# A change to a kernel

A Trainium2 kernel in Tile. Each change is traced through the code before it is run; then its result is given, and at the end why.

## The inputs

From the reference program:

~~~python
D_MODEL = 1024
BATCH = 1
SEQ = 256
DEPTH = 2
D_FF = 2816
EPS = 1e-6
FOURIER_GROUPS = 8
FOURIER_GROUP_DIM = 128
FOURIER_WIDTH = FOURIER_GROUPS * FOURIER_GROUP_DIM
DIL_PAIRS = ((128, 1), (512, 4), (2048, 16))
DIL_HEADS_PER_GROUP = 2
DIL_HEAD_DIM = 64
DIL_HEADS = DIL_HEADS_PER_GROUP * len(DIL_PAIRS)
DIL_WIDTH = DIL_HEADS * DIL_HEAD_DIM
DIL_OUT_WIDTH = DIL_HEADS_PER_GROUP * DIL_HEAD_DIM
DIFF_HEADS = 4
DIFF_HEAD_DIM = 64
DIFF_QK_WIDTH = DIFF_HEADS * 2 * DIFF_HEAD_DIM
DIFF_V_DIM = 2 * DIFF_HEAD_DIM
DIFF_V_WIDTH = DIFF_HEADS * DIFF_V_DIM
SUBLN_EPS = 1e-5
Q_BLOCK = 128
IN_WIDTH = FOURIER_WIDTH + 3 * DIL_WIDTH + 2 * DIFF_QK_WIDTH + DIFF_V_WIDTH
N_BRANCHES = 3
NUM_BUCKETS = 32
MAX_DISTANCE = 1024
N_BIAS_HEADS = DIL_HEADS + DIFF_HEADS
NEG_INF = -1e30
DEPTH_2 = 1
MOBA_HEADS = 8
MOBA_HEAD_DIM = 128
MOBA_WIDTH = MOBA_HEADS * MOBA_HEAD_DIM
MOBA_BLOCK = 256
MOBA_TOPK = 3
MOBA_QCHUNK = 32
ROPE_DIM = MOBA_HEAD_DIM // 4
ROPE_THETA = 500000.0
def setup_inputs(seed=0):
    out = dict(first_inputs(seed))
    for name, value in second_inputs(seed + 1).items():
        if name != "x":
            out[name + "_2"] = value
    return out
def setup_inputs(seed=0):
    import zlib
    import numpy as np
    out = dict(_drawn_inputs(seed))
    spreads = {}
    factors = {}
    for name, (base, spread) in spreads.items():
        noise = np.random.default_rng([zlib.crc32(name.encode()), seed]).standard_normal(out[name].shape)
        drawn = base * np.exp(spread * noise) if base else spread * noise
        out[name] = jnp.asarray(drawn.astype(out[name].dtype))
    for name, factor in factors.items():
        out[name] = (out[name] * factor).astype(out[name].dtype)
    return out
~~~

## The kernel

This version passes the check below. Parts that the changes do not touch are left out, as marked.

~~~python
import math
import numpy as np
import concourse.bacc as bacc
import concourse.bass as bass
import concourse.tile as tile
from concourse import mybir
from concourse.bass_utils import run_bass_kernel_spmd
FT = mybir.dt.float32
FR = mybir.dt.float32r
BF = mybir.dt.bfloat16
I32 = mybir.dt.int32
AF = mybir.ActivationFunctionType
OP = mybir.AluOpType
AX = mybir.AxisListType
PSUM = bass.MemoryType.PSUM
S, D, L = 256, 1024, 2
# ... lines 17 to 21 left out
def ks(w, lo, hi, c0, c1):
    return [(w, k, c0, c1) for k in range(lo, hi)]
# ... lines 24 to 35 left out
    tiles = [(d, k, 512 * n, 512 * n + 512) for n in range(2) for k in range(22)]
# ... lines 37 to 75 left out
def width(chunk):
    return sum(c1 - c0 for _, _, c0, c1 in chunk)
# ... lines 78 to 124 left out
def layout(a):
    o = {}
    parts = []
    for ch in dense_chunks():
        rows = [a[w][l][128 * k:128 * k + 128, c0:c1] for (w, l), k, c0, c1 in ch]
        parts.append(np.concatenate(rows, 1).ravel())
# ... lines 131 to 161 left out
def build(tc, I, out):
    nc = tc.nc
    I = {k[2:]: v for k, v in I.items()}
    V, A, T, G, SP = nc.vector, nc.scalar, nc.tensor, nc.gpsimd, nc.sync
# ... lines 166 to 169 left out
    def rep(ap, n, axis):
        dims = [list(d) for d in ap.ap]
        dims.insert(axis, [0, n])
# ... lines 173 to 184 left out
    ident, gains = head[:, :128], head[:, 128:].rearrange("p (a b) -> p a b", a=6)
# ... lines 186 to 199 left out
    class Stream:
# ... lines 201 to 211 left out
        def load(self, parts=1):
            while self.raw and self.d < len(self.ch):
                ap, w = self.ch[self.d]
                self.T[self.d], r = self.place()
                for i in range(parts):
                    sl = slice(w // parts * i, w // parts * (i + 1))
# ... lines 218 to 232 left out
        def rows(self, srcs):
            _, r = self.place()
# ... lines 235 to 237 left out
        def convert(self):
# ... lines 239 to 243 left out
            hi, lo = both[:, :1024], both[:, 1024:]
            r = r[:, h * w:h * w + w]
            A.activation(hi[:, :w], r, AF.Copy)
            V.tensor_tensor(lo[:, :w], r, hi[:, :w], OP.subtract)
            self.C[self.c] = (hi, lo)
# ... lines 249 to 258 left out
        def start(self):
            self.load(2)
            load_x(512, D)
            for _ in range(RAW - 1):
# ... lines 263 to 282 left out
    def split(hi, lo, src, scale=None):
        if scale is None:
            A.activation(hi, src, AF.Copy)
            V.tensor_tensor(lo, src, hi, OP.subtract)
        else:
            A.activation(hi, src, AF.Copy, scale=scale)
            V.scalar_tensor_tensor(lo, src, scale, hi, op0=OP.mult, op1=OP.subtract)
    def prod(ps, xh, xl, wh, wl, start, stop_):
        T.matmul(ps, lhsT=xh, rhs=wh, start=start, stop=False)
        T.matmul(ps, lhsT=xh, rhs=wl, start=False, stop=False)
        T.matmul(ps, lhsT=xl, rhs=wh, start=False, stop=stop_)
    def mm_tok(ps, X, klist, w, last, mid=None):
        n = len(klist) // 2
        for h in range(2):
            wh, wl = get()
            for t in range(2):
                sl = slice(128 * t, 128 * t + 128)
                for i, k in enumerate(klist[h * n:h * n + n]):
                    prod(ps[t][:, :w], X[0][:, k, sl], X[1][:, k, sl], wh[:, w * i:w * i + w], wl[:, w * i:w * i + w],
# ... lines 302 to 304 left out
    def wide(p, X, lo=0, hi=8):
        wh, wl = get()
        for i, k in enumerate(range(lo, hi)):
            w = slice(128 * i, 128 * i + 128)
            prod(p, wh[:, w], wl[:, w], X[0][:, k], X[1][:, k], k == 0, k == 7)
    def rms_power(o, ss, scale, eps):
        V.tensor_scalar(o, ss, scale, eps, op0=OP.mult, op1=OP.add)
# ... lines 312 to 329 left out
    jk = enter("junk", 1)
    stp = enter("stat", 5)
# ... lines 332 to 336 left out
    def bank(name="mm"):
        return psA.tile([128, 512], FT, name=name, tag="mm")
    def tbank(name="tp"):
        return psT.tile([128, 512], FT, name=name, tag="tp")
# ... lines 341 to 345 left out
    def side_steps():
# ... lines 347 to 356 left out
        yield
        p = tbank()
# ... lines 359 to 363 left out
        yield
        tiles = {}
# ... lines 366 to 372 left out
        for _ in range(3):
            yield
        for s in range(12):
            acc = ad1.tile([128, 512], FT, name="ada_acc", tag="acc")
            for k in range(8):
# ... lines 378 to 383 left out
                yield
            p = tbank()
            if s < 4:
# ... lines 387 to 389 left out
                sl = slice(4 * (s % 2), 4 * (s % 2) + 4)
                V.tensor_tensor(ada["cols"][:, s // 2, sl], p[:, :4], bc[:, s // 2, sl], OP.add)
            else:
                row = ad1.tile([1, 512], FT, name="ada_row", tag="row")
                sl = slice(512 * (s % 2), 512 * (s % 2) + 512)
# ... lines 395 to 398 left out
            yield
    def new_xt():
        return (xtp[0].tile([128, 8, S], FR, name="xth"), xtp[0].tile([128, 8, S], FR, name="xtl"))
    def turned(src, k, n=2):
        p = tbank()
        for i in range(n):
            for t in range(2):
                T.transpose(p[:, 256 * i + 128 * t:256 * i + 128 * t + 128],
                            src[:, t, 128 * (k + i):128 * (k + i) + 128], ident)
        return p
    def make_xt(X, src, half, gcol=None, after=None):
        for k in (4 * half, 4 * half + 2):
            p = turned(src, k)
            if gcol is None:
                split(two(X[0], k), two(X[1], k), p)
            else:
                for i in range(2):
                    split(X[0][:, k + i], X[1][:, k + i], p[:, 256 * i:256 * i + 256],
# ... lines 417 to 419 left out
    def sumsq(ss, src, half):
        for t in range(2):
            junk = jk.tile([128, 512], BF, name="junk")
            A.activation(junk, src[:, t, 512 * half:512 * half + 512], AF.Square,
                         accum_out=ss[:, 2 * half + t:2 * half + t + 1])
    def rms_of(ss, eps, name="rstd", pre=None):
        r = sm.tile([128, 2], FT, name=name)
        V.tensor_tensor(r, ss[:, 0:2], ss[:, 2:4], OP.add)
        if pre is not None:
            for _ in range(2):
# ... lines 430 to 432 left out
    class Norm:
        def __init__(self, gcol):
            self.g = gcol
            self.X = new_xt()
            self.ss = sm.tile([128, 4], FT, name="ss")
        def half(self, h, squares=True):
            make_xt(self.X, x, h, self.g, None if squares else st.convert)
            self.done = squares
            if squares:
                sumsq(self.ss, x, h)
        def rest(self):
            if not self.done:
                sumsq(self.ss, x, 0)
            self.half(1)
            self.r = rms_of(self.ss, 1e-6)
    def ffn(norm, following):
        X = norm.X
        with pool("ffn", 1) as fp, pool("ffw", 2) as fw:
# ... lines 451 to 456 left out
            for j in range(6):
                w = 512 if j < 5 else 256
                pg = [bank("g") for _ in range(2)]
# ... lines 460 to 463 left out
                def step(ps, lo, n):
                    mm_tok(ps, X, range(lo, lo + n), w, 7)
                if j == 0:
                    step(pg, 0, 4)
                    norm.rest()
                    pu = [bank("u") for _ in range(2)]
# ... lines 470 to 472 left out
                    step(pu, 4, 4)
                elif j < 5:
                    step(pg, 0, 4)
                    turn(*pend)
                    step(pg, 4, 4)
                    silu()
                    pu = [bank("u") for _ in range(2)]
                    step(pu, 0, 4)
                    step(pu, 4, 4)
                else:
                    step(pg, 0, 8)
                    turn(*pend)
                    silu()
                    pu = [bank("u") for _ in range(2)]
                    step(pu, 0, 8)
                h = fw.tile([128, 2, 512], FT, name="h")
                for t in range(2):
                    V.scalar_tensor_tensor(h[:, t, :w], pu[t][:, :w], norm.r[:, t:t + 1], s[:, t, :w],
                                           op0=OP.mult, op1=OP.mult)
                pend = (j, w, h)
            nxt = following()
            tiles = [(n, k) for n in range(2) for k in range(22)]
            for c in range(22):
                n, k = tiles[2 * c]
                if k == 0:
                    ps = [bank("d") for _ in range(2)]
                wh, wl = get()
                for t in range(2):
                    sl = slice(128 * t, 128 * t + 128)
                    for i in range(2):
                        w = slice(512 * i, 512 * i + 512)
                        prod(ps[t], hT[0][:, k + i, sl], hT[1][:, k + i, sl], wh[:, w], wl[:, w],
                             k + i == 0, k + i == 21)
                if k == 20:
                    sl = slice(512 * n, 512 * n + 512)
                    for t in range(2):
                        V.scalar_tensor_tensor(x[:, t, sl], ps[t], 0.5, x[:, t, sl], op0=OP.mult, op1=OP.add)
                if c == 1:
                    turn(*pend)
                if c == 14:
                    nxt.half(0)
            return nxt
    class Steps:
        def __init__(self, units):
            self.todo, self.live = list(units), []
        def step(self):
            if self.todo:
                self.live.append(self.todo.pop(0))
            for u in list(self.live):
                if next(u, "end") == "end":
                    self.live.remove(u)
            return bool(self.todo or self.live)
        def finish(self):
            while self.step():
                pass
            st.steps = None
    def mixer(l, norm, next_gain):
        X = norm.X
        lam_init = 0.8 - 0.6 * math.exp(-0.3 * l)
        mp = enter("mx", 1)
        qk = mp.tile([128, 14, S], FT, name="qk")
        bias_t = mp.tile([128, 4096], FT, name="bias", tag="bm")
        bias = bias_t[:, :3840].rearrange("p (a b) -> p a b", a=10)
        G.dma_start(bias, bass.AP(tensor=tables.tensor, offset=tables.offset + 127,
                                  ap=[[5119, 128], [512, 10], [1, 384]]))
        yaT = (mp.tile([128, 8, S], FR, name="yah"), mp.tile([128, 8, S], FR, name="yal"))
        rb = mp.tile([128, S], FT, name="rbc")
        lv = mp.tile([128, 4, 64], FT, name="lam_v")
        G.dma_start(lv, bass.AP(tensor=I["lam"].tensor, offset=I["lam"].offset + 256 * l,
                                ap=[[0, 128], [64, 4], [1, 64]]))
        sg = mp.tile([128, 1], FT, name="subln")
        G.dma_start(sg, I["subln"][:, l])
        fo = enter("fourier", 1)
        fw = enter("fouw", 2)
        dsr = fo.tile([128, 2, 256], FT, name="dft_s")
        G.dma_start(dsr, I["dft_seq"])
        dcr = fo.tile([128, 256], FT, name="dft_c")
        G.dma_start(dcr, I["dft_ch"])
        ds_ = (fo.tile([128, 2, 256], FR, name="dsh"), fo.tile([128, 2, 256], FR, name="dsl"))
        dc_ = (fo.tile([128, 256], FR, name="dch"), fo.tile([128, 256], FR, name="dcl"))
# ... lines 553 to 559 stand in the diff
        def row_rstd(dg):
            p = tbank()
            for t in range(2):
                T.matmul(p[:, 128 * t:128 * t + 128], lhsT=ones, rhs=dg[:, t], start=True, stop=True)
            A.activation(rb, p[:, :S], AF.Copy)
        ps = [[bank("a") for _ in range(2)] for _ in range(2)]
        for h in range(2):
            for n in range(2):
                mm_tok(ps[n], X, chunk4(h), 512, 7)
                if h == 0 and n == 0:
                    dg = after_first()
                if h == 1:
                    for t in range(2):
                        sl = slice(512 * n, 512 * n + 512)
                        split(ain[0][:, t, sl], ain[1][:, t, sl], ps[n][t], norm.r[:, t:t + 1])
                    if n == 0:
                        row_rstd(dg)
                        split(ds_[0], ds_[1], dsr)
                        split(dc_[0], dc_[1], dcr)
        def fourier_a(g2):
            p = bank("fou")
            for i in range(2):
                g = 2 * g2 + i
                for t in range(2):
                    prod(p[:, 256 * i:256 * i + 256], ain[0][:, t, 128 * g:128 * g + 128],
                         ain[1][:, t, 128 * g:128 * g + 128], ds_[0][:, t], ds_[1][:, t], t == 0, t == 1)
            r = (fw.tile([128, 2, 256], FR, name="frh"), fw.tile([128, 2, 256], FR, name="frl"))
            split(two(r[0], 0), two(r[1], 0), p)
            return r
        def fourier_b(g2, r):
            pc = bank("fou")[:, :260].rearrange("p (a b) -> p a b", a=2)
            psn = bank("fou")[:, :256].rearrange("p (a b) -> p a b", a=2)
            prod(pc, dc_[0][:, :128], dc_[1][:, :128], r[0][:, :, :130], r[1][:, :, :130], True, True)
            prod(psn, dc_[0][:, 128:], dc_[1][:, 128:], r[0][:, :, 128:], r[1][:, :, 128:], True, True)
            sn = fo.tile([128, 2, 127], FT, name="fsn")
            A.activation(sn, psn[:, :, 1:128], AF.Copy)
            y = fo.tile([128, 2, 256], FT, name="fy")
            V.tensor_copy(y[:, :, 0:129:128], pc[:, :, 0:129:128])
            V.tensor_tensor(y[:, :, 1:128], pc[:, :, 1:128], sn, OP.subtract)
            V.tensor_tensor(y[:, :, 255:128:-1], pc[:, :, 1:128], sn, OP.add)
            split(yaT[0][:, 2 * g2:2 * g2 + 2], yaT[1][:, 2 * g2:2 * g2 + 2], y)
        r = None
        for g in range(0, 14, 2):
            p = bank("qk")
            for i in range(2):
                wide(p[:, 256 * i:256 * i + 256], X)
            for i in range(2):
                isq = g + i < 3 or 6 <= g + i < 10
                V.scalar_tensor_tensor(qk[:, g + i], p[:, 256 * i:256 * i + 256], 0.125 if isq else 1.0, rb,
                                       op0=OP.mult, op1=OP.mult)
            f = g // 2
            if f < 5:
                nr = fourier_a(f) if f < 4 else None
                if r is not None:
                    fourier_b(f - 1, r)
                r = nr
        leave("fouw", "fourier")
        vp = enter("mv", 1)
        aw = enter("attw", 3)
        a1 = enter("att1", 2)
        zb = enter("zb", 1)
        vc = vp.tile([128, 2, 512], FT, name="vc")
        vb = vp.tile([128, 2, 384], FT, name="vb")
        ybT = (vp.tile([128, 1, S], FR, name="ybh"), vp.tile([128, 1, S], FR, name="ybl"))
        ycT = (vp.tile([128, 4, S], FR, name="ych"), vp.tile([128, 4, S], FR, name="ycl"))
        ybn = vp.tile([128, 2, 128], FT, name="ybn")
        z = vp.tile([128, 2, 2 * D + 512], FT, name="z")
        lam = vp.tile([128, 4], FT, name="lam")
        lp = a1.tile([128, 2, 64], FT, name="lamp", tag="pT")
        V.tensor_tensor(lp, lv[:, 0:2], lv[:, 2:4], OP.mult)
        V.tensor_reduce(lam[:, 0:2], lp, axis=AX.X, op=OP.add)
        A.activation(lam[:, 0:2], lam[:, 0:2], AF.Exp)
# ... lines 632 to 708 stand in the diff
            V.tensor_tensor(on, on, rep(ss, 128, 2), OP.mult)
            yield
            pt = tbank()
# ... lines 712 to 725 stand in the diff
            for h in range(2):
                mm_tok(ps, X, chunk4(h), w, 7)
            for t in range(2):
                A.activation(v[:, t], ps[t][:, :w], AF.Copy, scale=norm.r[:, t:t + 1])
        def gate(j, dst):
            bg = zb.tile([128, 512], FT, name="bg")
            G.dma_start(bg, bcast_row(I["b_gate"], 512, 3072 * l + 512 * j))
            ps = [bank("z") for _ in range(2)]
            for h in range(2):
                mm_tok(ps, X, chunk4(h), 512, 7)
            for t in range(2):
                V.scalar_tensor_tensor(dst[:, t], ps[t], norm.r[:, t:t + 1], bg, op0=OP.mult, op1=OP.add)
        def zs(i):
            return z[:, :, 512 * i:512 * i + 512]
        for i, j in enumerate((2, 3, 4, 5, 0)):
            gate(j, zs(i))
        att.finish()
        def sigmoid(i):
            A.activation(zs(i), zs(i), AF.Sigmoid)
        sigmoid(2)
        M_t = mp.tile([128, 2, 8, S], FR, name="mrg", tag="bm")
        M = (M_t[:, 0], M_t[:, 1])
        m = mp.tile([128, 2, D], FT, name="m", tag="qk")
        def gated(ps, zz, n, first):
            for t in range(2):
                mm = m[:, t, 512 * n:512 * n + 512]
                if first:
                    V.tensor_tensor(mm, ps[t], zz[:, t], OP.mult)
                else:
                    V.tensor_tensor(zz[:, t], ps[t], zz[:, t], OP.mult)
                    V.tensor_tensor(mm, mm, zz[:, t], OP.add)
        for n in range(2):
            ps = [bank("yc") for _ in range(2)]
            mm_tok(ps, ycT, chunk4(0), 512, 3, mid=lambda: sigmoid((3, 1)[n]))
            gated(ps, zs(2 + n), n, True)
        sigmoid(0)
        for n in range(2):
            ps = [bank("yb") for _ in range(2)]
            wh, wl = get()
            for t in range(2):
                sl = slice(128 * t, 128 * t + 128)
                prod(ps[t], ybT[0][:, 0, sl], ybT[1][:, 0, sl], wh[:, :512], wl[:, :512], True, True)
            gated(ps, zs(n), n, False)
        sigmoid(4)
        for n in range(2):
            if n:
                gate(1, zs(0))
                A.activation(zs(0), zs(0), AF.Sigmoid)
            ps = [bank("ya") for _ in range(2)]
            for h in range(2):
                mm_tok(ps, yaT, chunk4(h), 512, 7)
                if n == 1 and h == 0:
                    make_xt(M, m, 0)
            gated(ps, zs(0 if n else 4), n, False)
        nxt = Norm(next_gain)
        ps = [[bank("o") for _ in range(2)] for _ in range(2)]
        for h in range(2):
            for n in range(2):
                mm_tok(ps[n], M, chunk4(h), 512, 7,
                       mid=(lambda: nxt.half(0)) if h and n else None)
                if h == 0 and n == 0:
                    make_xt(M, m, 1)
                if h == 1:
                    sl = slice(512 * n, 512 * n + 512)
                    for t in range(2):
                        V.tensor_tensor(x[:, t, sl], ps[n][t], x[:, t, sl], OP.add)
        leave("zb", "att1", "attw", "mv", "mx")
        return nxt
    class FinalNorm:
        def __init__(self):
            self.gg = gg = enter("gg", 1, side="right")
            self.gex = gg.tile([128, 12, 128], FR, name="gex")
            self.gmask = gg.tile([128, 7, 128], I32, name="gmask")
            self.gwt = gg.tile([17, 512], FT, name="gwt")
            p = enter("sec", 1, side="right")
            self.gf = p.tile([128, D], FT, name="gf")
            n1 = p.tile([128, 8], FT, name="n1")
            gxr = p.tile([128, 12, 128], FT, name="gxr")
            for t, src in ((self.gf, bcast_row(I["g_final"], D)), (n1, I["norm1"]), (gxr, I["gla_exp"]),
                           (self.gmask, I["gla_mask"]), (self.gwt, I["gla_gate"])):
# ... lines 806 to 808 left out
            self.ss = p.tile([128, 4], FT, name="ssx")
            self.sg = p.tile([128, 4], FT, name="ssg")
            self.A1 = p.tile([128, 8], FT, name="A1")
        def half(self, h):
            sl = slice(512 * h, 512 * h + 512)
            for t in range(2):
                V.tensor_tensor(self.xg[:, t, sl], x[:, t, sl], self.gf[:, sl], OP.mult)
            sumsq(self.ss, x, h)
# ... lines 817 to 819 left out
        def rest(self):
            self.half(1)
            V.scalar_tensor_tensor(self.A1, ada["cols"][:, 1], 1.0, self.n1, op0=OP.add, op1=OP.mult)
            ss, sg = self.ss, self.sg
            V.tensor_tensor(ss[:, 0:2], ss[:, 0:2], ss[:, 2:4], OP.add)
            V.tensor_scalar(ss[:, 2:4], ss[:, 0:2], 1e-5 / D, 1e-11, op0=OP.mult, op1=OP.add)
            V.tensor_tensor(sg[:, 0:2], sg[:, 0:2], sg[:, 2:4], OP.add)
            V.scalar_tensor_tensor(sg[:, 0:2], sg[:, 0:2], 1.0 / D, ss[:, 2:4], op0=OP.mult, op1=OP.add)
            G.tensor_tensor(sg[:, 0:2], sg[:, 0:2], mhalf[:, :2], op=OP.pow)
            rms_power(ss[:, 0:2], ss[:, 0:2], 1.0 / D, 1e-6)
            return ss[:, 0:2], sg[:, 0:2]
    def second_mixer(norm):
# ... lines 832 to 839 left out
        X = new_xt()
        lw = MB.tile([128, 8, S], FT, name="lw", tag="mv")
        def h1(half):
            sl = slice(512 * half, 512 * half + 512)
            V.tensor_scalar(xs[:, 0, sl], xg[:, 0, sl], rr[:, 0:1], None, op0=OP.mult)
            A.activation(xs[:, 1, sl], xg[:, 1, sl], AF.Copy, scale=rr[:, 1:2])
            for k in range(4 * half, 4 * half + 4, 2):
                p = turned(xs, k)
                for i in range(k, k + 2):
                    pi = p[:, 256 * (i - k):256 * (i - k) + 256]
                    A.activation(X[0][:, i], pi, AF.Identity, scale=A1[:, i:i + 1], bias=B1[:, i:i + 1])
                    V.tensor_scalar(lw[:, i], pi, A1[:, i:i + 1], B1[:, i:i + 1], op0=OP.mult, op1=OP.add)
                    V.tensor_tensor(X[1][:, i], lw[:, i], X[0][:, i], OP.subtract)
# ... lines 853 to 862 left out
        def rotate(ps, dst, n):
            nat = nt.tile([128, 2, 512], FT, name="nat")
            for t in range(2):
                A.activation(nat[:, t], ps[t], AF.Copy)
# ... lines 867 to 878 left out
        def turn():
            while pend:
                nat, dst, n = pend.pop(0)
                for c in (0, 2):
                    p = turned(nat, c)
                    A.activation(two(dst, 4 * n + c), p, AF.Copy)
        ps = [[bank("q") for _ in range(2)] for _ in range(2)]
        for h in range(2):
            for n in range(2):
                mm_tok(ps[n], X, chunk4(h), 512, 7)
# ... lines 889 to 899 left out
        def moba_unit(h):
            p = bank("msc")
# ... lines 902 to 907 left out
            f = stp.tile([128, 8], FT, name="mf")
            V.tensor_reduce(f[:, 0:1], e[:, 0:128], axis=AX.X, op=OP.max, negate=True)
            V.tensor_reduce(f[:, 1:2], e[:, 128:384], axis=AX.X, op=OP.max, negate=True)
            V.tensor_scalar(f[:, 0:2], f[:, 0:2], sc, None, op0=OP.mult)
            yield
            A.activation(e[:, 0:128], e[:, 0:128], AF.Exp, scale=sc, bias=f[:, 0:1], accum_out=f[:, 2:3])
            A.activation(e[:, 128:384], e[:, 128:384], AF.Exp, scale=sc, bias=f[:, 1:2], accum_out=f[:, 3:4])
            V.reciprocal(f[:, 4:6], f[:, 2:4])
            yield
            pt = tbank()
            for i in range(3):
                T.transpose(pt[:, 128 * i:128 * i + 128], e[:, 128 * i:128 * i + 128], ident)
            pT = mw.tile([128, 3, 128], FT, name="mpT")
            A.activation(pT.rearrange("p a b -> p (a b)"), pt[:, :384], AF.Copy)
            yield
            po = bank("mpv")
            hs = slice(128 * h, 128 * h + 128)
            T.matmul(po[:, 0:128], lhsT=pT[:, 0], rhs=mv[:, 0, hs], start=True, stop=True)
            for i in range(2):
                T.matmul(po[:, 128:256], lhsT=pT[:, 1 + i], rhs=mv[:, i, hs], start=i == 0, stop=i == 1)
            for t in range(2):
                V.tensor_scalar(oa[:, t, hs], po[:, 128 * t:128 * t + 128], f[:, 4 + t:5 + t], None, op0=OP.mult)
        att = Steps([moba_unit(h) for h in range(8)])
        for dst in (kT, mv):
            for n in range(2):
                ps = [bank("kv") for _ in range(2)]
                for h in range(2):
                    mm_tok(ps, X, chunk4(h), 512, 7)
                    if h == 0:
                        turn()
                    if dst is mv and n == 0 and h == 0:
                        st.steps = att
                if dst is kT:
                    rotate(ps, kT, n)
                else:
                    for t in range(2):
                        A.activation(mv[:, t, 512 * n:512 * n + 512], ps[t], AF.Copy)
# ... lines 945 to 950 left out
        for g in range(0, 8, 2):
            p = bank("gqk")
            for i in range(2):
                wide(p[:, 256 * i:256 * i + 256], X)
            hh = g % 4
            A.activation(QK[:, hh:hh + 2, 1 if g < 4 else 0], p.rearrange("p (a b) -> p a b", a=2), AF.Copy,
                         scale=sc if g < 4 else 1.0)
        p = bank("glow")
        for h in range(2):
            wide(p[:, :S], X, 4 * h, 4 * h + 4)
        V.tensor_copy(gl[0:16], p[0:16, :S])
        lsw = enter("lsw", 1)
        def forget():
            mn = lsw.tile([128, 2, 512], FT, name="lsmin")
            ab = lsw.tile([128, 2, 512], FT, name="lsabs")
            for t in range(2):
                pz = bank("gz")
# ... lines 968 to 970 left out
            yield
            A.activation(ab, ab, AF.Exp)
            A.activation(ab, ab, AF.Ln, bias=1.0)
            yield
# ... lines 975 to 979 left out
        for n in range(2):
            ps = [bank("gv") for _ in range(2)]
            for h in range(2):
                mm_tok(ps, X, chunk4(h), 512, 7)
# ... lines 984 to 986 left out
            for t in range(2):
                A.activation(gv[:, t, 512 * n:512 * n + 512], ps[t], AF.Copy)
        leave("lsw")
        att.finish()
# ... lines 991 to 1000 left out
        def gla_unit(h, t):
            tok = slice(128 * t, 128 * t + 128)
            E = gw.tile([128, 8, 128], FT, name="gE")
            for half in range(2):
                p = bank("gex")
# ... lines 1006 to 1009 left out
                A.activation(E[:, 4 * half:4 * half + 4].rearrange("p a b -> p (a b)"), p, AF.Exp)
# ... lines 1011 to 1020 left out
            yield
            Sc = gw.tile([128, 2, 128], FT, name="gS")
            p = [bank("gp"), bank("gp")]
# ... lines 1024 to 1027 left out
            if t == 1:
                px = tbank()
                T.matmul(px[:, 0:128], lhsT=cross[h], rhs=E[:, 7], start=True, stop=True)
                A.activation(Sc[:, 1], px[:, 0:128], AF.Copy)
            V.tensor_tensor(Sc[:, 0], p[0][:, 0:128], ident, OP.mult)
# ... lines 1033 to 1035 left out
            yield
            vs = slice(256 * h, 256 * h + 256)
            po = bank("go")
            T.matmul(po[:, :256], lhsT=Sc[:, 0], rhs=gv[:, t, vs], start=True, stop=t == 0)
            if t == 1:
                T.matmul(po[:, :256], lhsT=Sc[:, 1], rhs=gv[:, 0, vs], start=False, stop=True)
            A.activation(ob[:, t, vs], po[:, :256], AF.Copy)
            junk = jk.tile([128, 512], BF, name="junk")
            A.activation(junk[:, :256], ob[:, t, vs], AF.Square, accum_out=obs[:, 4 * t + h:4 * t + h + 1])
        att = st.steps = Steps([gla_unit(h, t) for h in range(4) for t in range(2)])
        zb = enter("zb", 2)
        for j in range(6):
            ps = [bank("z") for _ in range(2)]
            for h in range(2):
                mm_tok(ps, X, chunk4(h), 512, 7)
            if j < 2:
                for t in range(2):
                    A.activation(gr[:, t, 512 * j:512 * j + 512], ps[t], AF.Copy)
# ... lines 1054 to 1058 left out
        att.finish()
# ... lines 1060 to 1064 left out
        for h in range(4):
            for t in range(2):
                vs = slice(256 * h, 256 * h + 256)
# ... lines 1068 to 1083 left out
        for n in range(2):
            for b, src in enumerate((oaT, obT)):
                ps = [bank("y") for _ in range(2)]
                for h in range(2):
# ... lines 1088 to 1092 left out
                    if n == 1 and b == 0 and h == 1:
                        router.bias()
# ... lines 1095 to 1097 left out
        ps = [[bank("o") for _ in range(2)] for _ in range(2)]
        router.place(z[:, :, D:], ob, m)
        st.more(p2, ("r2", "r3", "r0", "r1"))
        for h in range(2):
            for n in range(2):
# ... lines 1103 to 1106 left out
                if h == 1:
                    sl = slice(512 * n, 512 * n + 512)
# ... lines 1109 to 1122 left out
    class Router:
        def __init__(self):
# ... lines 1125 to 1156 left out
            self.ss = sm.tile([128, 4], FT, name="ss")
# ... lines 1158 to 1162 left out
        def bias(self):
            p = tbank()
# ... lines 1165 to 1173 left out
        def squares(self, n):
            sumsq(self.ss, x, n)
            if n:
                self.r = rms_of(self.ss, 1e-5)
        def turn(self, n):
            if n:
                self.p = [bank("logits") for _ in range(2)]
                self.partial(0)
            for t in range(2):
                p = tbank()
                for i in range(4):
                    T.transpose(p[:, 128 * i:128 * i + 128],
                                self.xa[:, t, 512 * n + 128 * i:512 * n + 128 * i + 128], ident)
                A.activation(self.hT[:, 4 * n:4 * n + 4, 128 * t:128 * t + 128],
                             p.rearrange("p (a b) -> p a b", a=4), AF.Copy)
# ... lines 1189 to 1195 left out
        def choose(self):
            lgt, sel, m8, pos, den, h2, hn = self.lgt, self.sel, self.m8, self.pos, self.den, self.h2, self.hn
            def normed(n):
                sl = slice(512 * n, 512 * n + 512)
                A.activation(hn[:, 1, sl], self.xa[:, 1, sl], AF.Copy, scale=self.r[:, 1:2])
# ... lines 1201 to 1203 left out
                for t in range(2):
                    A.activation(h2[0][:, t, sl], hn[:, t, sl], AF.Copy)
            def rest(n):
                sl = slice(512 * n, 512 * n + 512)
# ... lines 1208 to 1220 left out
            p = tbank()
# ... lines 1222 to 1230 left out
            p = tbank()
            for t in range(2):
                T.matmul(p[:, 0:NE], lhsT=ones, rhs=sel[:, t], start=t == 0, stop=t == 1)
            V.tensor_reduce(den[0:1, 0:1], p[0:1, 0:NE], axis=AX.X, op=OP.max)
# ... lines 1235 to 1239 left out
        def weigh(self):
            wgt, den = self.wgt, self.den
            for t in range(2):
                A.activation(wgt[:, t], self.lgt[:, t], AF.Exp, bias=self.nm[:, t:t + 1])
            V.tensor_tensor(wgt, wgt, self.sel, OP.mult)
            V.tensor_reduce(den[:, 0:2], wgt, axis=AX.X, op=OP.add)
            V.reciprocal(den[:, 2:4], den[:, 0:2])
# ... lines 1247 to 1249 left out
    def moe(router):
# ... lines 1251 to 1264 left out
        class Group:
# ... lines 1266 to 1274 left out
            def gather(self, k, p):
                for b in range(2):
                    sl = slice(128 * (k + b), 128 * (k + b) + 128)
# ... lines 1278 to 1281 left out
                A.activation(self.x[:, k:k + 2].rearrange("p k e s -> p (k e s)"), p, AF.Copy)
            def weights(self, e):
                ds_ = []
                for t in range(2):
                    d = w2.tile([128, 2, 2, SL], FT, name="wdup")
                    oh = self.oh[:, t].bitcast(FT)
                    for i in range(2):
                        n = 4 * self.g + e + i
                        A.activation(d[:, i], rep(oh[:, SL * (e + i):SL * (e + i + 1)], 2, 1), AF.Copy,
                                     scale=wgt[:, t, n:n + 1])
                    ds_.append(d)
                def turn():
                    p = hbank("wts")
                    for t in range(2):
                        for i in range(2):
                            T.transpose(p[:, 256 * i + 128 * t:256 * i + 128 * t + 128],
                                        ds_[t][:, i].rearrange("p a b -> p (a b)"), ident)
                    A.activation(self.w[:, e:e + 2].rearrange("p a b c -> p (a b c)"), p, AF.Copy)
# ... lines 1300 to 1305 left out
        def combine(e):
            for t in range(2):
                for n in range(2):
                    r = slice(64 * n, 64 * n + 64)
# ... lines 1310 to 1314 left out
        def hidden(e, a, between):
            X = grp[e // 4].x
            ph = hbank("hid")
            for m in range(4):
# ... lines 1319 to 1321 left out
                for c in range(2):
                    both(ph, X[:, 2 * m + c, e % 4], w, c, m + c == 0, m + c == 4)
                between()
            hs = w2.tile([128, 512], FT, name="hs")
            A.activation(hs, ph, AF.Copy)
            later(2, lambda: activate(e, a, hs))
        def activate(e, a, hs):
            pf = pfp.tile([128, 8, SL], FT, name="pf")
            for c in range(4):
                T.transpose(pf[:, 2 * c:2 * c + 2].rearrange("p a b -> p (a b)"), hs[:, 128 * c:128 * c + 128], ident)
# ... lines 1332 to 1339 left out
        def outputs(e, m):
            if m == 0:
                pos_[0] = pop.tile([128, 512], FT, name="po")
            po = pos_[0]
            w = st.whole()
            for c in range(2):
                both(po, act[e][:, 4 * (m // 2) + 2 * c + m % 2], w, c, m + c == 0, m + c == 4)
            if m == 3:
                osb[e] = w2.tile([128, 512], FT, name="osb")
                A.activation(osb[e], po, AF.Copy)
                if e < NE - 1:
                    later(2, lambda: combine(e))
        def bias_part():
            p = hbank("wT")
            for t in range(2):
                T.transpose(p[:NE, 128 * t:128 * t + 128], wgt[:, t], ident)
            A.activation(router.wT.rearrange("p a b -> p (a b)"), p[:NE, :256], AF.Copy)
# ... lines 1357 to 1360 left out
        ss = sm.tile([128, 4], FT, name="ss")
        def gated_sum(t):
            for n in range(2):
                sl = slice(512 * n, 512 * n + 512)
# ... lines 1365 to 1368 left out
        def squares(n, t):
            junk = jk.tile([128, 512], BF, name="junk")
            A.activation(junk, x[:, t, 512 * n:512 * n + 512], AF.Square, accum_out=ss[:, 2 * n + t:2 * n + t + 1])
        grp[0].gather(0, y[0][0])
        for q in range(2 * NE + 1):
# ... lines 1374 to 1377 left out
            if q == 6:
                count = nc.values_load(router.most[:, 0:1], min_val=0, max_val=S,
                                       skip_runtime_bounds_check_because="a count of at most S tokens")
# ... lines 1381 to 1386 left out
            if q == 2 * NE:
                fin.extend(st.rows((bcast_row(mods, D, 3 * D), bcast_row(I["final_norm"], D))))
# ... lines 1389 to 1415 left out
        def final():
            for t in range(2):
                r = sm.tile([128, 1], FT, name="rfin")
                V.tensor_tensor(r, ss[:, t:t + 1], ss[:, 2 + t:3 + t], OP.add)
                rms_power(r, r, 1.0 / D, 1e-5)
                if t:
                    V.tensor_tensor(ys[:, t], x[:, t], fin[1], OP.mult)
                    A.activation(ys[:, t], ys[:, t], AF.Copy, scale=r)
# ... lines 1424 to 1426 left out
        with tc.If(count > SL):
            with tc.For_i(0, NE, 1) as e:
                rest(e, fp, f1, pp, h2, slots, fin[0])
            for n in range(2):
                sumsq(ss, x, n)
# ... lines 1432 to 1435 left out
    def rest(e, fp, f1, pp, h2, slots, g2):
        one = bass.ds(e, 1)
# ... lines 1438 to 1449 left out
        for b in range(1, S // SL):
            ohf = f1.tile([128, 2, SL], FT, name="rohf")
            oh = f1.tile([128, 2, SL], FR, name="roh")
            pt = bk("rt")
            for t in range(2):
# ... lines 1455 to 1457 left out
                T.transpose(pt[:SL, 128 * t:128 * t + 128], ohf[:, t], ident)
            wt = f1.tile([SL, 2, 128], FT, name="rwt")
            V.tensor_copy(wt.rearrange("p a b -> p (a b)"), pt[:SL, :256])
# ... lines 1461 to 1470 left out
            for hf in range(2):
                ps = [bk("rh") for _ in range(2)]
# ... lines 1473 to 1480 left out
                for jj in range(2):
                    for c in range(4):
                        o = 2 * c + jj
                        T.transpose(pf[:, SL * o:SL * o + SL], hs[:, jj, 128 * c:128 * c + 128], ident[:SL, :SL])
# ... lines 1485 to 1492 left out
            ps = [bk("ro") for _ in range(2)]
# ... lines 1494 to 1498 left out
            for n in range(2):
                os_ = f1.tile([SL, 512], FT, name="ros")
                V.tensor_copy(os_, ps[n][:SL, :])
                sl = slice(512 * n, 512 * n + 512)
                for t in range(2):
                    p = bk("rc")
# ... lines 1505 to 1508 left out
    with tc.manual_schedule():
# ... lines 1510 to 1521 left out
        for _ in side:
# ... lines 1523 to 1531 left out
    I = {k: nc.dram_tensor(k, v.shape, mybir.dt.from_np(v.dtype), kind="ExternalInput").ap() for k, v in arrays.items()}
# ... lines 1533 to 1537 left out
~~~

## The check

Each version is built for the chip and then run in the instruction-level simulator with its race detector on. The run must end, and the outputs must be finite and agree with the reference within bounds. A version can fail by a data race, a semaphore race, a deadlock, NaN or inf, wrong values, a read of memory that it has not written, or a refusal by the build. The simulator fills memory that was never written with NaN and refuses most reads of bytes that still belong to an earlier tile. Tile gives a tile its slot at its first write; tiles of one tag take their slots in the order in which the code first writes them, while other ready work may be reordered; a deadlock over slots is found when the kernel is built.

## Change 1, to the kernel above

~~~diff
--- before.py
+++ after.py
@@ -553,7 +553,7 @@
         ain = (fo.tile([128, 2, D], FR, name="ah"), fo.tile([128, 2, D], FR, name="al"))
         def after_first():
             norm.rest()
-            dg = mp.tile([128, 2, 128], FT, name="diag")
+            dg = fo.tile([128, 2, 128], FT, name="diag")
             for t in range(2):
                 V.tensor_scalar(dg[:, t], ident, norm.r[:, t:t + 1], None, op0=OP.mult)
             return dg
@@ -632,77 +632,98 @@
         V.tensor_tensor(lam[:, 2:3], lam[:, 1:2], lam[:, 0:1], OP.subtract)
         V.tensor_scalar(lam[:, 3:4], lam[:, 2:3], -lam_init, None, op0=OP.add)
         nlam = lam[:, 3:4]
-        def dil_unit(s, qt):
-            rows = slice(64 * s, 64 * s + 64)
+        def dil_unit(qt):
             q = slice(128 * qt, 128 * qt + 128)
             c = slice(128, 384) if qt == 0 else slice(0, 256)
-            lo = aw.tile([128, 3, 256], FT, name="dlog", tag="lo")
-            p = [bank("dsc"), bank("dsc")]
+            p = [bank("dsc") for _ in range(3)]
+            los = [aw.tile([128, 3, 256], FT, name="dlog", tag="lo") for _ in range(2)]
+            def at(s, i):
+                n = (i + s) % 3
+                return p[n][:, 256 * s:256 * s + 256]
             for i in range(3):
-                T.matmul(p[i // 2][:, 256 * (i % 2):256 * (i % 2) + 256], lhsT=qk[rows, i, q], rhs=qk[rows, 3 + i],
-                         start=True, stop=True)
-            V.tensor_tensor(lo[:, 0:2], p[0].rearrange("p (a b) -> p a b", a=2), bias[:, s:s + 3:2, c], OP.add)
-            V.tensor_tensor(lo[:, 2], p[1][:, :256], bias[:, 4 + s, c], OP.add)
-            mx = stp.tile([128, 4], FT, name="dmx")
-            V.tensor_reduce(mx[:, 0:1], lo, axis=AX.XY, op=OP.max, negate=True)
-            yield
-            A.activation(lo, lo, AF.Exp, bias=mx[:, 0:1], accum_out=mx[:, 1:2])
-            V.reciprocal(mx[:, 2:3], mx[:, 1:2])
-            yield
-            pT = a1.tile([128, 6, 128], FT, name="dpT", tag="pT")
-            ps = [tbank(), tbank()]
-            for i in range(6):
-                T.transpose(ps[i // 4][:, 128 * (i % 4):128 * (i % 4) + 128],
-                            lo[:, i // 2, 128 * (i % 2):128 * (i % 2) + 128], ident)
-            A.activation(pT[:, 0:4].rearrange("p a b -> p (a b)"), ps[0], AF.Copy)
-            A.activation(pT[:, 4:6].rearrange("p a b -> p (a b)"), ps[1][:, :256], AF.Copy)
-            yield
-            po = bank("dpv")
-            for i in range(6):
-                hh = 2 * (i // 2) + s
-                T.matmul(po[:, :64], lhsT=pT[:, i], rhs=vb[:, i % 2, 64 * hh:64 * hh + 64],
-                         start=i == 0, stop=i == 5)
-            V.tensor_scalar(ybn[:, qt, 64 * s:64 * s + 64], po[:, :64], mx[:, 2:3], None, op0=OP.mult)
+                for s in range(2):
+                    rows = slice(64 * s, 64 * s + 64)
+                    T.matmul(at(s, i), lhsT=qk[rows, i, q], rhs=qk[rows, 3 + i], start=True, stop=True)
+            mx = stp.tile([128, 8], FT, name="dmx")
+            for i in range(3):
+                for s in range(2):
+                    V.tensor_tensor(los[s][:, i], at(s, i), bias[:, 2 * i + s, c], OP.add)
+            for s in range(2):
+                V.tensor_reduce(mx[:, s:s + 1], los[s], axis=AX.XY, op=OP.max, negate=True)
+            yield
+            for s in range(2):
+                A.activation(los[s], los[s], AF.Exp, bias=mx[:, s:s + 1], accum_out=mx[:, 2 + s:3 + s])
+            V.reciprocal(mx[:, 4:6], mx[:, 2:4])
+            yield
+            pTs = {}
+            def turned_p(s):
+                pTs[s] = pT = a1.tile([128, 6, 128], FT, name="dpT", tag="pT")
+                ps = [tbank(), tbank()]
+                for i in range(6):
+                    T.transpose(ps[i // 4][:, 128 * (i % 4):128 * (i % 4) + 128],
+                                los[s][:, i // 2, 128 * (i % 2):128 * (i % 2) + 128], ident)
+                A.activation(pT[:, 0:4].rearrange("p a b -> p (a b)"), ps[0], AF.Copy)
+                A.activation(pT[:, 4:6].rearrange("p a b -> p (a b)"), ps[1][:, :256], AF.Copy)
+            def weighted(s):
+                po = bank("dpv")
+                for i in range(6):
+                    hh = 2 * (i // 2) + s
+                    T.matmul(po[:, :64], lhsT=pTs[s][:, i], rhs=vb[:, i % 2, 64 * hh:64 * hh + 64],
+                             start=i == 0, stop=i == 5)
+                V.tensor_scalar(ybn[:, qt, 64 * s:64 * s + 64], po[:, :64], mx[:, 4 + s:5 + s], None, op0=OP.mult)
+            turned_p(0)
+            yield
+            weighted(0)
+            turned_p(1)
+            yield
+            weighted(1)
         yct = {}
         def diff_unit(h, qt):
             q = slice(128 * qt, 128 * qt + 128)
             c = slice(128, 384) if qt == 0 else slice(0, 256)
             p = [bank("fsc"), bank("fsc")]
+            for j in range(2):
+                for m in range(2):
+                    rows = slice(64 * m, 64 * m + 64)
+                    T.matmul(p[m][:, 256 * j:256 * j + 256], lhsT=qk[rows, 6 + h + j, q], rhs=qk[rows, 10 + h + j],
+                             start=True, stop=True)
+            lo = aw.tile([128, 2, 2, 256], FT, name="flog", tag="lo")
             for m in range(2):
-                rows = slice(64 * m, 64 * m + 64)
-                T.matmul(p[m][:, :256], lhsT=qk[rows, 6 + h, q], rhs=qk[rows, 10 + h], start=True, stop=True)
-            lo = aw.tile([128, 2, 256], FT, name="flog", tag="lo")
-            for m in range(2):
-                V.tensor_tensor(lo[:, m], p[m][:, :256], bias[:, 6 + h, c], OP.add)
-            f = stp.tile([128, 8], FT, name="fst")
-            V.tensor_reduce(f[:, 0:2], lo, axis=AX.X, op=OP.max, negate=True)
-            yield
-            for m in range(2):
-                A.activation(lo[:, m], lo[:, m], AF.Exp, bias=f[:, m:m + 1], accum_out=f[:, 2 + m:3 + m])
+                V.tensor_tensor(lo[:, :, m], p[m].rearrange("p (a b) -> p a b", a=2), bias[:, 6 + h:8 + h, c], OP.add)
+            f = stp.tile([128, 16], FT, name="fst")
+            V.tensor_reduce(f[:, 0:4], lo.rearrange("p a b c -> p (a b) c"), axis=AX.X, op=OP.max, negate=True)
+            yield
+            for j in range(2):
+                for m in range(2):
+                    i = 2 * j + m
+                    A.activation(lo[:, j, m], lo[:, j, m], AF.Exp, bias=f[:, i:i + 1], accum_out=f[:, 4 + i:5 + i])
             if h == 0:
                 yct[qt] = [vp.tile([128, 4], FT, name=f"frc{qt}"), vp.tile([128, 4], FT, name=f"fss{qt}")]
-            V.reciprocal(f[:, 4:6], f[:, 2:4])
-            V.tensor_copy(yct[qt][0][:, h:h + 1], f[:, 4:5])
-            V.scalar_tensor_tensor(f[:, 6:7], f[:, 2:3], nlam, f[:, 5:6], op0=OP.mult, op1=OP.mult)
-            V.scalar_tensor_tensor(lo[:, 0], lo[:, 1], f[:, 6:7], lo[:, 0], op0=OP.mult, op1=OP.add)
+            V.reciprocal(f[:, 8:12], f[:, 4:8])
+            V.tensor_copy(yct[qt][0][:, h:h + 2], f[:, 8:12:2])
+            V.scalar_tensor_tensor(f[:, 12:14], f[:, 4:8:2], nlam, f[:, 9:12:2], op0=OP.mult, op1=OP.mult)
+            for j in range(2):
+                V.scalar_tensor_tensor(lo[:, j, 0], lo[:, j, 1], f[:, 12 + j:13 + j], lo[:, j, 0], op0=OP.mult, op1=OP.add)
             yield
             pt = tbank()
-            for i in range(2):
-                T.transpose(pt[:, 128 * i:128 * i + 128], lo[:, 0, 128 * i:128 * i + 128], ident)
-            aT = a1.tile([128, 2, 128], FT, name="faT", tag="pT")
-            A.activation(aT.rearrange("p a b -> p (a b)"), pt[:, :256], AF.Copy)
+            for i in range(4):
+                T.transpose(pt[:, 128 * i:128 * i + 128], lo[:, i // 2, 0, 128 * (i % 2):128 * (i % 2) + 128], ident)
+            aT = a1.tile([128, 4, 128], FT, name="faT", tag="pT")
+            A.activation(aT.rearrange("p a b -> p (a b)"), pt, AF.Copy)
             yield
             if h == 0:
                 yct[qt].append(vp.tile([128, 4, 128], FT, name="fon"))
             rc, ss, on = yct[qt]
             po = bank("fpv")
-            for i in range(2):
-                T.matmul(po[:, :128], lhsT=aT[:, i], rhs=vc[:, i, 128 * h:128 * h + 128],
-                         start=i == 0, stop=i == 1)
-            V.tensor_scalar(on[:, h], po[:, :128], rc[:, h:h + 1], None, op0=OP.mult)
-            junk = jk.tile([128, 512], BF, name="junk")
-            A.activation(junk[:, :128], on[:, h], AF.Square, accum_out=ss[:, h:h + 1])
-            if h < 3:
+            for i in range(4):
+                j = i // 2
+                T.matmul(po[:, 128 * j:128 * j + 128], lhsT=aT[:, i], rhs=vc[:, i % 2, 128 * (h + j):128 * (h + j) + 128],
+                         start=i % 2 == 0, stop=i % 2 == 1)
+            for j in range(2):
+                V.tensor_scalar(on[:, h + j], po[:, 128 * j:128 * j + 128], rc[:, h + j:h + j + 1], None, op0=OP.mult)
+                junk = jk.tile([128, 512], BF, name="junk")
+                A.activation(junk[:, :128], on[:, h + j], AF.Square, accum_out=ss[:, h + j:h + j + 1])
+            if h == 0:
                 return
             rms_power(ss, ss, 1.0 / 128, 1e-5)
             V.tensor_scalar(ss, ss, 1.0 - lam_init, None, op0=OP.mult)
@@ -712,14 +733,15 @@
             for i in range(4):
                 T.transpose(pt[:, 128 * i:128 * i + 128], on[:, i], ident)
             split(ycT[0][:, :, q], ycT[1][:, :, q], pt.rearrange("p (a b) -> p a b", a=4), sg)
+        def pause():
+            return iter(())
         def fin_b():
-            yield
-            yield
-            yield
+            for _ in range(4):
+                yield
             p = turned(ybn, 0, 1)
             split(ybT[0][:, 0], ybT[1][:, 0], p[:, :S])
-        att = Steps([diff_unit(h, qt) for qt in range(2) for h in range(4)] +
-                    [dil_unit(s, qt) for qt in range(2) for s in range(2)] + [fin_b()])
+        att = Steps([diff_unit(0, 0), diff_unit(2, 0), pause(), diff_unit(0, 1), pause(), diff_unit(2, 1), pause(),
+                     dil_unit(0), pause(), dil_unit(1), fin_b()])
         st.steps = att
         for v, w in ((vc, 512), (vb, 384)):
             ps = [bank("v") for _ in range(2)]
~~~

### Trace

1. The hunks, in order.
- Hunk 1: `dg` ("diag", [128,2,128] FT) moves from pool `mp` to pool `fo`.
- Hunk 2a: `dil_unit(qt)` now does both heads `s`. It uses three "mm" banks, two `los` tiles of tag "lo", `mx` of 8 columns, and two `pT` tiles of tag "pT" over four yields.
- Hunk 2b: `diff_unit(h, qt)` does heads h and h+1. `lo` becomes [128,2,2,256], `f` has 16 columns, `aT` is [128,4,128], and `po` holds two groups.
- Hunk 3: `pause()` is added, `fin_b` gets four yields, and the `Steps` list is new.

2. Is `dg` alive in `fo` when read? It is written in `after_first` (h=0, n=0) and read in `row_rstd(dg)` (h=1, n=0). Both come before `leave("fouw", "fourier")`. `fo` grows by 2·128·4 = 1024 B and `mp` shrinks by the same amount, so the Fourier-phase total is unchanged. Its tag "diag" has one tile per layer.

3. PSUM placement in `dil_unit`: `at(s, i)` is bank `(i+s)%3`, columns 256s to 256s+256.
- s=0: banks 0, 1, 2, columns 0:256.
- s=1: banks 1, 2, 0, columns 256:512.

All six regions are distinct. Each matmul is `start=True, stop=True`. The Trainium skill, PSUM — Partial Sum Buffer, says a first matmul clears the bits of the bank but not its data. So (1,0) in bank 1 survives (0,1), and nothing accumulates.

4. Do two row tiles write one bank at once? `rows` is 0:64 for s=0 and 64:128 for s=1, so these are different row tiles. The issue order, as (i, s) → bank, is:
- (0,0) → 0, (0,1) → 1
- (1,0) → 1, (1,1) → 2
- (2,0) → 2, (2,1) → 0

The pair issued for one `i` uses different banks. But (i=0, s=1, rows 64:128) is followed directly by (i=1, s=0, rows 0:64), both into bank 1 on partitions 0:128. (1,1) and (2,0) do the same on bank 2. Bank 0 is written by row tile 0 first and by row tile 64 last.

The same PSUM page says different row tiles cannot use one bank at the same time, that software must synchronise them, and that such a pair raises the collision error. The Trainium skill, TensorE: Matmul & The Clock Gate, says matmuls in different row groups run concurrently, with starts a few ns apart. Program order of start and end therefore does not keep them apart.

Does a line close this? The loop holds only the six `T.matmul` calls. The `V.tensor_tensor` readers come after all six, so no other engine's instruction forces a wait between them. Tile orders two TensorE instructions on a tile by queue only. The old unit used one `rows` for both of its banks, so this sharing is new. The suspicion stands, for qt=0 and qt=1 in each layer.

5. `diff_unit` score matmuls: `p[m]` receives only rows 64m to 64m+64, for j=0 and j=1. Each bank sees a single row tile and neighbouring matmuls alternate banks, so this place is clean. `qk` indices reach 6+2+1 = 9 and 10+3 = 13, inside 14. `bias[:, 6+h:8+h]` reaches index 9 of 10. `lo[:, :, m]` is [128,2,256] indexed by j, which matches `p[m]` split with a=2. There is one PSUM input per VectorE instruction.

6. Statistics in `f`, with index i = 2j+m.
- Negated maxima sit in 0:4, sums in 4:8, reciprocals in 8:12.
- `f[:, 8:12:2]` is columns 8 and 10, the reciprocals for m=0, as the old `f[:, 4:5]` was.
- `f[:, 4:8:2]` (sums, m=0) times `nlam` times `f[:, 9:12:2]` (reciprocals, m=1) goes to 12:14.

This equals the old formula per head. The transposes read `lo[:, i//2, 0, …]`, and `aT[:, i]` pairs with `vc[:, i%2]` of head h+j. The groups in `po` run i=0,1 and then i=2,3, so they are never open together. `if h == 0: return` leaves h=2 to finish after `ss` columns 0 to 3 are written.

In `dil_unit`, bias index 2i+s matches the old s, s+2, s+4. `mx` uses 0:2, 2:4 and 4:6 consistently.

7. Step schedule. One unit joins per step, and `pause()` is removed at once. A=diff(0,0) joins at step 1, B=diff(2,0) at 2, C=diff(0,1) at 4, D=diff(2,1) at 6, E=dil(0) at 8, F=dil(1) at 10, `fin_b` at 11.

Tag "lo" has 3 slots. Lifetimes, from first write to last transpose:
- A 1–3, B 2–4, C 4–6, D 6–8.
- E0 8–10, E1 8–11, F0 10–12, F1 10–13.

At step 8, D's transposes are emitted before E starts, so two slots are live afterwards. At step 10, E's `turned_p(0)` is emitted before F starts, which leaves E1, F0 and F1: exactly 3. No slot cycle forms.

8. Tag "pT" has 2 slots. A 3–4, B 4–5, C 6–7, D 8–9, E0 10–11, E1 11–12, F0 12–13, F1 13–14. `weighted(0)` precedes `turned_p(1)`, so at most two are live. `stp` has 5 slots and at most three units overlap.

"fon" has one slot. The qt=0 tile is last read by B at step 6, and the qt=1 tile is first written by C at step 7.

9. `fin_b` joins at step 11. It yields at steps 11 to 14 and reads `ybn` at step 15. F's `weighted(1)` is emitted at step 14, so every part of `ybn` is written first.

When `vc` (first read at step 4) and `vb` (step 11) are written depends on how often `get()` steps, and those lines are left out. The first `vc` read stays at step 4 as before. The first `vb` read moves from step 12 to step 11.

10. Space. The "lo" slot grows from 3072 B to 4096 B, which is +3072 B over three slots. `mp` is 1024 B smaller, and `stp` grows by at most 160 B. E needs three "mm" banks instead of two, possibly beside an open pair from `mm_tok`. The size of `psA` and the SBUF total are in lines left out, so neither sum can be formed.

11. Weighing. The arithmetic, indices and SBUF slot counts hold in steps 5 to 9. The one fault the printed lines show is step 4. `at(s, i)` puts back-to-back matmuls of row tiles 64 and 0 into bank 1, then into bank 2, with only queue order between them. This happens on every schedule, first in `dil_unit(0)` of layer 0. A shortage of "mm" banks or SBUF at build time is possible and would come earlier, but the printed lines do not show it. The forecast is a PSUM bank conflict reported as a data race.

Verdict before the run: it fails with a data race (chance of passing: 20 in 100).

### Result

The version failed with a data race.

~~~text
PsumBankConflict: PSUM bank conflict (core 0): PE WRITE(dsc_2768) and the earlier PE WRITE(dsc_2768) both use PSUM bank 5, partitions 0-31, and nothing orders them: the earlier instruction is PE instruction #1653 and engine PE is only synchronized with PE instructions through #1623. PSUM collision: two Tensor Engine matmuls from different row tiles (stationary operands at SBUF partitions 64 and 0, tiling mode 64x128) write the same PSUM bank quadrant (partitions 0-127 and 0-127) without ordering. The PE array runs different row tiles of one tiling mode concurrently; on trn2 this is NRT error 1004 (PSUM_COLLISION) at 4 or more fp32 columns per matmul and silently wrong sums at 1-2 columns.
Prior Instruction I-2773 :  PE Matmult out=[dt.float32@dsc_2768_set+256:[[512, 128], [1, 256]]] in=[dt.float32@qk_1587_set+230144:[[3584, 64], [1, 256]], dt.float32@qk_1587_set+229376:[[3584, 64], [1, 128]]] start_tensor_calc=True stop_tensor_calc=True tile_size=(64, 128) tile_position=(64, 0) 
Current Instruction I-2774 :  PE Matmult out=[dt.float32@dsc_2768_set:[[512, 128], [1, 256]]] in=[dt.float32@qk_1587_set+1024:[[3584, 64], [1, 256]], dt.float32@qk_1587_set+256:[[3584, 64], [1, 128]]] start_tensor_calc=True stop_tensor_calc=True tile_size=(64, 128) tile_position=(0, 0) 
~~~

## Trying a fix

Step 4 found this: `at(s, i)` lets row tiles 64 and 0 share a bank. I-2773 at `dsc_2768_set+256` is s=1, i=0; I-2774 at `+0` is s=0, i=1. Each bank needs one row tile, or a wait between tiles; separate banks per s suffice.

~~~diff
--- before.py
+++ after.py
@@ -636,17 +636,21 @@
             q = slice(128 * qt, 128 * qt + 128)
             c = slice(128, 384) if qt == 0 else slice(0, 256)
-            p = [bank("dsc") for _ in range(3)]
             los = [aw.tile([128, 3, 256], FT, name="dlog", tag="lo") for _ in range(2)]
-            def at(s, i):
-                n = (i + s) % 3
-                return p[n][:, 256 * s:256 * s + 256]
-            for i in range(3):
+            def score(p, s, i, j):
+                rows = slice(64 * s, 64 * s + 64)
+                T.matmul(p[s][:, 256 * j:256 * j + 256], lhsT=qk[rows, i, q], rhs=qk[rows, 3 + i],
+                         start=True, stop=True)
+            p = [bank("dsc") for _ in range(2)]
+            for i in range(2):
                 for s in range(2):
-                    rows = slice(64 * s, 64 * s + 64)
-                    T.matmul(at(s, i), lhsT=qk[rows, i, q], rhs=qk[rows, 3 + i], start=True, stop=True)
+                    score(p, s, i, i)
+            for s in range(2):
+                V.tensor_tensor(los[s][:, 0:2], p[s].rearrange("p (a b) -> p a b", a=2), bias[:, s:s + 3:2, c], OP.add)
+            p = [bank("dsc") for _ in range(2)]
+            for s in range(2):
+                score(p, s, 2, 0)
+            for s in range(2):
+                V.tensor_tensor(los[s][:, 2], p[s][:, :256], bias[:, 4 + s, c], OP.add)
             mx = stp.tile([128, 8], FT, name="dmx")
-            for i in range(3):
-                for s in range(2):
-                    V.tensor_tensor(los[s][:, i], at(s, i), bias[:, 2 * i + s, c], OP.add)
             for s in range(2):
                 V.tensor_reduce(mx[:, s:s + 1], los[s], axis=AX.XY, op=OP.max, negate=True)
~~~

Every `dsc` tile now has a single row tile, and the two s still alternate. The unit takes four tiles, but the first pair is read by its adds before the second pair is first written, so two slots suffice for progress, fewer than three. A reused slot waits for those adds. The bias indices stay s, s+2, s+4. The remaining risk is a fault that the race hid, such as the earlier `vb` read, or a wrong value. Chance of passing: 86 in 100.

The patched version passed the check.

The pass confirms that separate `dsc` tiles per `s` remove the race, and that neither the `vb` read nor a wrong value lay behind it, in the simulator, not on a chip. It cures the fault. It gives up the single run of six score matmuls: the i=2 pair stands after the first adds, and a unit takes four `dsc` tiles instead of three. The printed lines show no other place to mend.

## Why change 1 failed

The rule comes from the Trainium skill, PSUM — Partial Sum Buffer: matmuls of different row tiles of one tiling mode must not write one bank quadrant unsynchronised, and disjoint columns do not help. Before the change, one unit used one `rows` for both of its banks.

The fault is also one that a chip would meet: with 256 fp32 columns per matmul, the skill page gives error 1004 (not run on a chip).

The trace in hindsight. Step 4 decided it: it named the pair (i=0, s=1) then (i=1, s=0) on one bank before the run.

The second pair of step 4, on `p[2]`, was not reached before the first report; the patched version does not have it. Step 9 (timing of `vc` and `vb`) and step 10 (space, size of `psA`) rested on left-out lines and said so. The failing run settles step 10: the build accepted three "mm" banks and the larger "lo" slots. The patched version keeps the same `Steps` list, and its pass settles step 9 in the simulator.

To carry over. When a change issues matmuls whose operands start at different SBUF partitions (here 0 and 64) close together, list the PSUM tile each one writes in issue order. Check that no 32-partition quadrant of one bank receives two row tiles of one tiling mode without a wait or an explicit drain between them; disjoint columns do not protect it, while separate banks or separate quadrants do.
